# A change to a kernel

A Trainium2 kernel in Tile. Each change is traced through the code before it is run; then its result is given, and at the end why.

## The inputs

From the reference program:

~~~python
D_MODEL = 1024
BATCH = 1
SEQ = 512
DEPTH = 2
N_MIXERS = 2
N_A = (DEPTH + 1) // 2
N_B = DEPTH // 2
HG_HEAD_DIM = 128
HG_HEADS = D_MODEL // HG_HEAD_DIM
HG_DIM = HG_HEADS * HG_HEAD_DIM
HG_CHUNK = 64
D_INNER = 2 * D_MODEL
SSM_HEAD_DIM = 64
SSM_HEADS = D_INNER // SSM_HEAD_DIM
SSM_GROUPS = 8
SSM_HPG = SSM_HEADS // SSM_GROUPS
SSM_STATE = 128
SSM_CONV = 5
SSD_CHUNK = 128
GN = SSM_GROUPS * SSM_STATE
CONV_DIM = D_INNER + 2 * GN
B_PROJ = 2 * D_INNER + 2 * GN + 2 * SSM_HEADS
D_FF = ((8 * D_MODEL // 3 + 255) // 256) * 256
FFN_CONV = 3
EPS = 1e-6
kernel_name = "hgrn2_mamba2_convglu_bidir_hybrid"
_first_inputs = setup_inputs
_narrow_inputs = setup_inputs
~~~

The reference program's inputs, by name, type and shape:

~~~text
x: float32 [1, 512, 1024]
norm1_w: float32 [2, 1024]
norm2_w: float32 [2, 1024]
a_w_in: float32 [1, 1024, 5120]
a_lb_logits: float32 [3, 1024]
a_norm_w: float32 [1, 128]
a_w_out: float32 [1, 1024, 1024]
b_w_in: float32 [1, 1024, 6208]
b_conv_w: float32 [1, 5, 4096]
b_conv_b: float32 [1, 4096]
b_dt_bias: float32 [1, 2, 32]
b_a_log: float32 [1, 2, 32]
b_d_skip: float32 [1, 32]
b_norm_w: float32 [1, 2048]
b_w_out: float32 [1, 2048, 1024]
ffn_w_in: float32 [2, 1024, 5632]
ffn_conv_w: float32 [2, 3, 2816]
ffn_conv_b: float32 [2, 2816]
ffn_w_out: float32 [2, 2816, 1024]
final_norm_w: float32 [1024]
~~~

## The kernel

This version passes the check below.

~~~python
from collections import deque
from contextlib import ExitStack
import concourse.bass as bass
import concourse.tile as tile
from concourse import mybir
from concourse._compat import with_exitstack
from concourse.masks import make_identity
F32 = mybir.dt.float32
F32R = mybir.dt.float32r
I32 = mybir.dt.int32
U8 = mybir.dt.uint8
AF = mybir.ActivationFunctionType
ALU = mybir.AluOpType
PSUM = bass.MemoryType.PSUM
DRAM = bass.MemoryType.DRAM
P = 128
Q = 32
T = 512
NB = T // P
D = 1024
ND = D // P
EPS = 1e-6
HGH = 8
DI = 2048
NG = 8
NH = 32
DFF = 2816
NFF = DFF // P
FHALF = (12, 10)
HEADS = ((66, 136), (90, 170), (133, 209), (169, 250), (213, 292), (248, 315), (293, 353), (314, 368))
HSTEPS = (1, 1, 2, 3, 4, 5, 6, 7, 8.3, 9.5, 10, 11, 12)
MAMBA = [(c[0], int(c[1:])) for c in "p0 z0 p1 z1 p2 z2 o1 p3 o1 z3 o2 p4 z4 o2 p5 z5 o2 p6 z6 p7 z7 o8".split()]
STEPS = (33, 44, 45, 50, 53, 57, 61, 66, 71, 77, 78, 81, 89)
LATE = {0: 18, 3: 2, 5: 3, 6: 3}
DTCOL = 64
SZ = 3
ARTANH = (0.11619523831039165, 0.1085165786592581, 0.14296291676788242, 0.19999850679099573, 0.33333333668798704)
def fl(t):
    return t.rearrange("p a b -> p (a b)")
def view(ap, offset, dims):
    return bass.AP(tensor=ap.tensor, offset=ap.offset + offset, ap=[ap.ap[0], *dims])
@with_exitstack
def tile_trunk(ctx: ExitStack, tc: tile.TileContext, x, norm1_w, norm2_w, a_w_in, a_lb_logits, a_norm_w, a_w_out,
               b_w_in, b_conv_w, b_conv_b, b_dt_bias, b_a_log, b_d_skip, b_norm_w, b_w_out,
               ffn_w_in, ffn_conv_w, ffn_conv_b, ffn_w_out, final_norm_w, out):
    nc = tc.nc
    V, A, G, PE = nc.vector, nc.scalar, nc.gpsimd, nc.tensor
    cst = ctx.enter_context(tc.tile_pool(name="cst", bufs=1))
    wp = ctx.enter_context(tc.tile_pool(name="wp", bufs=2))
    ps = ctx.enter_context(tc.tile_pool(name="ps", bufs=3, space=PSUM))
    dram = ctx.enter_context(tc.tile_pool(name="dram", bufs=1, space=DRAM))
    def proj_ps():
        return ps.tile([P, T], F32, tag="pp", name="pp", bufs=3)
    def misc_ps():
        return ps.tile([P, T], F32, tag="pm", name="pm", bufs=5)
    ident = cst.tile([P, P], F32, name="ident")
    make_identity(nc, ident)
    ones = cst.tile([P, P], F32, name="ones")
    V.memset(ones, 1.0)
    nhalf = cst.tile([P, NB], F32, name="nhalf")
    A.activation(nhalf, ones[:, 0:NB], AF.Copy, scale=-0.5)
    h = [cst.tile([P, T], F32, name=f"h{d}") for d in range(ND)]
    uhi = [cst.tile([P, T], F32R, name=f"uhi{d}") for d in range(ND)]
    ulo = [cst.tile([P, T], F32R, name=f"ulo{d}") for d in range(ND)]
    rbc = cst.tile([P, T], F32, name="rbc")
    ssum = cst.tile([P, T], F32, name="ssum")
    rtok = cst.tile([P, NB], F32, name="rtok")
    masks = {}
    colp = cst.tile([P, 4, P], F32, name="colp")
    coln = cst.tile([P, 16], F32, name="coln")
    dtbias = cst.tile([P, 1], F32, name="dtbias")
    nega = cst.tile([P, 1], F32, name="nega")
    lb = cst.tile([P, 8], F32, name="lb")
    olb = cst.tile([P, 8], F32, name="olb")
    W_N1 = (4, 0)
    def col(w, i):
        return (coln if w[0] == 4 else colp[:, w[0], :])[:, w[1] + i:w[1] + i + 1]
    def pv(p):
        return p.rearrange("p (a b) -> p a b", b=P)
    def bmask(m):
        return m.unsqueeze(1).to_broadcast([P, NB, m.shape[1]])
    plan, ready = deque(), deque()
    def want(key, parts, nk):
        for k0 in range(0, nk, 4):
            plan.append((key, [x[k0 * P:min(nk, k0 + 4) * P] for x in parts]))
    def want_out(key, w_out, k0, nk):
        for c in range(4):
            want((key, c), [w_out[k0 * P:(k0 + nk) * P, c * 256:(c + 1) * 256]], nk)
    def load(parts):
        nk = parts[0].shape[0] // P
        raw = wp.tile([P, 4, 256], F32, tag="raw", name="raw", bufs=3)
        c0 = 0
        for src in parts:
            n = src.shape[1]
            nc.sync.dma_start(raw[:, :nk, c0:c0 + n], src.rearrange("(k p) c -> p k c", p=P))
            c0 += n
        return raw, nk, c0
    def halves(raw, nk, c0):
        hi = wp.tile([P, 4, 256], F32R, tag="whi", name="whi", bufs=4)
        lo = wp.tile([P, 4, 256], F32R, tag="wlo", name="wlo", bufs=4)
        r = raw[:, :nk, :c0]
        A.copy(hi[:, :nk, :c0], r)
        V.tensor_tensor(lo[:, :nk, :c0], r, hi[:, :nk, :c0].bitcast(F32), ALU.subtract)
        return hi, lo
    def fetch(n):
        while plan and len(ready) < n:
            k, parts = plan.popleft()
            ready.append((k, halves(*load(parts))))
    def take(key, ahead=2):
        got = []
        while (ready or plan) and (ready[0][0] if ready else plan[0][0]) == key:
            if not ready:
                k, parts = plan.popleft()
                ready.append((k, halves(*load(parts))))
            got.append(ready.popleft()[1])
        assert got, key
        fetch(ahead)
        def part(i, k, c0, n=P):
            return got[k // 4][i][:, k % 4, c0:c0 + n]
        return part
    def mm3(dst, lhi, llo, rhi, rlo, start, stop):
        PE.matmul(dst, lhi, rhi, start=start, stop=False)
        PE.matmul(dst, lhi, rlo, start=False, stop=False)
        PE.matmul(dst, llo, rhi, start=False, stop=stop)
    def proj_ch(p, w, c0):
        yield from proj_chs([(p, w, c0)])
    def proj_chs(ps):
        for k in range(ND):
            for p, w, c0 in ps:
                mm3(p, w(0, k, c0), w(1, k, c0), uhi[k], ulo[k], k == 0, k == ND - 1)
            if k % 2:
                yield 2 * len(ps)
    def proj_tok(p, w, blks):
        for i, b in enumerate(blks):
            bs = slice(b * P, b * P + P)
            for k in range(ND):
                mm3(p[:, i * 256:(i + 1) * 256], uhi[k][:, bs], ulo[k][:, bs], w(0, k, 0, 256), w(1, k, 0, 256),
                    k == 0, k == ND - 1)
                if k % 4 == 3:
                    yield 2
    def weave(fill, jobs, t=0):
        todo = sorted(((t, i) for i, (_, times) in enumerate(jobs) for t in times), reverse=True)
        for c in fill:
            t += c
            while todo and todo[-1][0] <= t:
                next(jobs[todo.pop()[1]][0], None)
        while todo:
            next(jobs[todo.pop()[1]][0], None)
    def run(g):
        for _ in g:
            pass
    def prep(d, w, tmp):
        split(d, w, h[d])
        squares(d, tmp)
    def split(d, w, src):
        A.activation(uhi[d], src, AF.Copy, scale=col(w, d))
        V.scalar_tensor_tensor(ulo[d], src, col(w, d), uhi[d].bitcast(F32), ALU.mult, ALU.subtract)
    def squares(d, tmp, ts=slice(0, T), add=True):
        if d == 0:
            A.activation(ssum[:, ts], h[d][:, ts], AF.Square)
        else:
            sq = tmp.tile([P, T], F32, tag="pr", name="sq", bufs=2)
            A.activation(sq[:, ts], h[d][:, ts], AF.Square)
            if not add:
                return sq
            V.tensor_tensor(ssum[:, ts], ssum[:, ts], sq[:, ts], ALU.add)
    def stats(tmp, blocks=range(NB), more=()):
        pst = misc_ps()
        for b in blocks:
            for n, s in enumerate((ssum, *more)):
                for j in range(0, P, Q):
                    PE.matmul(pst[j:j + Q, b:b + 1], s[:, b * P + j:b * P + j + Q], ones[:, 0:1],
                              start=n == 0, stop=n == len(more))
        bs = slice(blocks[0], blocks[-1] + 1)
        ms = tmp.tile([P, NB], F32, tag="ms", name="ms", bufs=2)
        V.tensor_scalar(ms[:, bs], pst[:, bs], 1.0 / D, EPS, ALU.mult, ALU.add)
        G.tensor_tensor(rtok[:, bs], ms[:, bs], nhalf[:, bs], ALU.pow)
    def spread(tmp):
        dg = tmp.tile([P, T], F32, tag="pr", name="dg", bufs=2)
        for b in range(NB):
            V.tensor_scalar(dg[:, b * P:(b + 1) * P], ident, rtok[:, b:b + 1], None, ALU.mult)
        pb = misc_ps()
        PE.matmul(pb, ones, dg, start=True, stop=True)
        A.copy(rbc, pb)
    def out_proj(key, yhi, ylo, after):
        nk = len(yhi)
        for c in range(4):
            w = take((key, c))
            for i in range(2):
                d = 2 * c + i
                p = proj_ps()
                for k in range(nk):
                    mm3(p, w(0, k, i * P), w(1, k, i * P), yhi[k], ylo[k], k == 0, k == nk - 1)
                    if k % 2:
                        yield 2
                V.tensor_tensor(h[d], h[d], p, ALU.add)
                if after is not None:
                    after(d)
    w_in = a_w_in[0]
    for j in range(HGH // 2):
        for i in range(5):
            want(("a", j, i), [w_in[:, 1024 * i + 256 * j:1024 * i + 256 * (j + 1)]], ND)
    want_out("ao0", a_w_out[0], 0, 6)
    want_out("ao1", a_w_out[0], 6, 2)
    def want_ffn(l):
        w_in, f = ffn_w_in[l], 0
        for n in FHALF:
            for f0 in range(f, f + n, 2):
                want((l, "g", f0), [w_in[:, f0 * P:f0 * P + 256]], ND)
                want((l, "v", f0), [w_in[:, DFF + f0 * P:DFF + f0 * P + 256]], ND)
            want_out((l, f), ffn_w_out[l], f, n)
            f += n
    want_ffn(0)
    w_in = b_w_in[0]
    nout = 0
    for step in MAMBA:
        g = step[1]
        if step[0] == "p":
            want(("bc", g), [w_in[:, 4096 + P * g:4096 + P * (g + 1)], w_in[:, 5120 + P * g:5120 + P * (g + 1)]], ND)
            if g == 0:
                want("dt", [w_in[:, 6144:6208]] * 2, ND)
            want(("x", g), [w_in[:, 2048 + 256 * g:2048 + 256 * (g + 1)]], ND)
        elif step[0] == "z":
            want(("z", g), [w_in[:, 256 * g:256 * (g + 1)]], ND)
        else:
            for n in range(g):
                k, c = min(nout // 4 * 2, 6), nout % 4
                k1 = min(k + 2, 7)
                want((("bo", k), c), [b_w_out[0][2 * k * P:2 * k1 * P, c * 256:(c + 1) * 256]], 2 * (k1 - k))
                nout += 1
    assert nout == 16
    want_out(("bo", 7), b_w_out[0], 14, 2)
    want_ffn(1)
    xp_ctx = ExitStack()
    ip = xp_ctx.enter_context(tc.tile_pool(name="inp", bufs=1, reuse_waits="tile"))
    xt = ip.tile([P, 4, NB, 256], F32, name="xt")
    rows = ip.tile([P, 4, P], F32, name="rows")
    n1 = ip.tile([16, P], F32, name="n1")
    nc.scalar.dma_start(n1, norm1_w.rearrange("l (d p) -> (l d) p", p=P))
    def load_x(c):
        nc.sync.dma_start(xt[:, c], x[0, :, c * 256:(c + 1) * 256].rearrange("(b p) f -> p b f", p=P))
    def rowload(g, r, src):
        n = src.shape[0]
        nc.sync.dma_start(rows[r:r + n, g, :], src)
        return (g, r)
    load_x(0)
    parts = [plan.popleft()[1] for _ in range(4)]
    raws = [None] * 4
    raws[0] = load(parts[0])
    load_x(1)
    raws[2] = load(parts[2])
    load_x(2)
    load_x(3)
    raws[1] = load(parts[1])
    W_LB = rowload(0, 24, a_lb_logits.rearrange("l (d p) -> (l d) p", p=P))
    W_N2 = rowload(0, 0, norm2_w.rearrange("l (d p) -> (l d) p", p=P))
    W_FN = rowload(0, 16, final_norm_w.rearrange("(d p) -> d p", p=P))
    W_AN = rowload(0, 48, a_norm_w)
    W_BN = rowload(0, 49, b_norm_w.rearrange("l (d p) -> (l d) p", p=P))
    W_CB = rowload(0, 65, b_conv_b.rearrange("l (d p) -> (l d) p", p=P))
    cw = b_conv_w[0].rearrange("k (d p) -> (k d) p", p=P)
    rowload(1, 0, cw[0:P])
    rowload(2, 0, cw[P:160])
    fw = ffn_conv_w.rearrange("l k (d p) -> l (k d) p", p=P)
    W_FW = [rowload(2, 32, fw[0]), rowload(3, 0, fw[1])]
    W_FB = rowload(3, 66, ffn_conv_b.rearrange("l (d p) -> (l d) p", p=P))
    for r in (0, 64):
        nc.sync.dma_start(dtbias[r:r + 64], b_dt_bias[0].rearrange("a (b c) -> (a b) c", c=1))
        nc.sync.dma_start(nega[r:r + 64], b_a_log[0].rearrange("a (b c) -> (a b) c", c=1))
    raws[3] = load(parts[3])
    def convcol(tap, i):
        return colp[:, 1 + tap // 4, (tap % 4) * 32 + i:(tap % 4) * 32 + i + 1]
    def first_masks():
        si = ip.tile([P, P], I32, name="si")
        ti = ip.tile([P, P], I32, name="ti")
        G.iota(si, pattern=[[0, P]], base=0, channel_multiplier=1)
        G.iota(ti, pattern=[[1, P]], base=0, channel_multiplier=0)
        xf = ip.tile([P, Q], F32, name="xf")
        ge = ip.tile([P, Q], F32, name="ge")
        V.tensor_tensor(mU, si, ti, ALU.is_le)
        si, ti = si[:, 0:Q], ti[:, 0:Q]
        V.tensor_tensor(si, si, ti, ALU.bitwise_xor)
        V.tensor_scalar(si, si, Q - 1, None, ALU.bitwise_and)
        V.tensor_copy(xf, si)
        masks[0] = cst.tile([P, Q], U8, name="m0")
        V.tensor_scalar(masks[0], xf, 0.0, None, ALU.is_equal)
        for m in (2, 4, 8, 16):
            masks[m] = cst.tile([P, Q], U8, name=f"m{m}")
            V.tensor_scalar(ge, xf, float(m), None, ALU.is_ge)
            V.scalar_tensor_tensor(masks[m], xf, float(2 * m), ge, ALU.is_lt, ALU.mult)
    def params():
        for g, n in enumerate((97, 128, 98, 110)):
            pt = misc_ps()
            PE.transpose(pt[:, :n], rows[:n, g, :], ident[:n, :n])
            V.tensor_copy(colp[:, g, :n], pt[:, :n])
        l0, l1, l2 = (colp[:, 0, W_LB[1] + 8 * i:W_LB[1] + 8 * i + 8] for i in range(3))
        lmx = ip.tile([P, 8], F32, name="lmx")
        lex = ip.tile([P, 3, 8], F32, name="lex")
        lsm = ip.tile([P, 8], F32, name="lsm")
        V.tensor_tensor(lmx, l0, l1, ALU.max)
        V.tensor_tensor(lmx, lmx, l2, ALU.max)
        for i, l in enumerate((l0, l1, l2)):
            V.tensor_tensor(lex[:, i, :], l, lmx, ALU.subtract)
        yield
        A.activation(fl(lex), fl(lex), AF.Exp)
        A.activation(nega, nega, AF.Exp)
        V.tensor_scalar(nega, nega, -1.0, None, ALU.mult)
        V.tensor_tensor(lsm, lex[:, 0, :], lex[:, 1, :], ALU.add)
        V.tensor_tensor(lsm, lsm, lex[:, 2, :], ALU.add)
        V.reciprocal(lsm, lsm)
        V.tensor_tensor(lb, lex[:, 0, :], lsm, ALU.mult)
        V.tensor_scalar(olb, lb, -1.0, 1.0, ALU.mult, ALU.add)
    px = {}
    def come(*ds):
        for d in ds:
            px[d] = misc_ps()
            for b in range(NB):
                PE.transpose(px[d][:, b * P:(b + 1) * P], xt[:, d // 2, b, (d % 2) * P:(d % 2 + 1) * P], ident)
    def stay(*ds):
        for d in ds:
            V.tensor_copy(h[d], px[d])
    first = [proj_ps(), proj_ps(), proj_ps(), misc_ps()]
    def first_products(t, k0, nk, w):
        for k in range(k0, k0 + nk):
            for i in range(2):
                ws = slice(i * P, (i + 1) * P)
                mm3(first[2 * t + i], w[0][:, k % 4, ws], w[1][:, k % 4, ws], uhi[k], ulo[k], k == 0, k == ND - 1)
    mU = cst.tile([P, P], U8, name="mU")
    with tc.manual_schedule(engines={mybir.EngineType.PE, mybir.EngineType.DVE, mybir.EngineType.Activation}):
        pt = misc_ps()
        for _ in range(16):
            PE.transpose(pt[:, P:2 * P], ident, ident)
        first_masks()
        PE.transpose(pt[:, :16], n1, ident[:16, :16])
        V.tensor_copy(coln, pt[:, :16])
        come(0, 1, 2, 3)
        split(0, W_N1, px[0])
        split(1, W_N1, px[1])
        w = halves(*raws[0])
        first_products(0, 0, 2, w)
        stay(0, 1)
        come(4, 5)
        split(2, W_N1, px[2])
        split(3, W_N1, px[3])
        first_products(0, 2, 2, w)
        stay(2, 3)
        come(6, 7)
        w = halves(*raws[2])
        split(4, W_N1, px[4])
        split(5, W_N1, px[5])
        first_products(1, 0, 4, w)
        stay(4, 5)
        w = halves(*raws[1])
        split(6, W_N1, px[6])
        split(7, W_N1, px[7])
        first_products(0, 4, 4, w)
        stay(6, 7)
        w = halves(*raws[3])
        fetch(2)
        sq = ip.tile([P, 4, 256], F32, name="sq")
        sqs = ip.tile([P, NB], F32, name="sqs")
        for b in range(NB):
            A.activation(sq, xt[:, :, b, :], AF.Square, accum_out=sqs[:, b:b + 1])
        lower = params()
        next(lower)
        first_products(1, 4, 2, w)
        ms = ip.tile([P, NB], F32, name="ms")
        V.tensor_scalar(ms, sqs, 1.0 / D, EPS, ALU.mult, ALU.add)
        G.tensor_tensor(rtok, ms, nhalf, ALU.pow)
        spread(ip)
        run(lower)
        first_products(1, 6, 2, w)
        fetch(4)
    xp_ctx.close()
    def hgrn2():
        st = ExitStack()
        pool = st.enter_context(tc.tile_pool(name="hg", bufs=1, reuse_waits="tile"))
        yhi = [pool.tile([P, T], F32R, name=f"yhi{i}") for i in range(HGH)]
        ylo = [pool.tile([P, T], F32R, name=f"ylo{i}") for i in range(HGH)]
        def t2k(tag, bufs, name=None):
            return pool.tile([P, T], F32, tag=tag, name=name or tag, bufs=bufs)
        heads = {}
        def proj_pair(j):
            q, F = [], []
            if j > 0:
                wq = take(("a", j, 0))
            for i in range(2):
                if j == 0:
                    p = first[i]
                else:
                    p = proj_ps()
                    yield from proj_ch(p, wq, i * P)
                t = t2k("pr", 2)
                V.tensor_tensor(t, p, rbc, ALU.mult)
                s = t2k("sg_", 1)
                A.activation(s, t, AF.Sigmoid)
                q.append(t2k("q", 3))
                V.tensor_tensor(q[i], t, s, ALU.mult)
                F.append(pool.tile([P, 2, T], F32, tag="F", name="F", bufs=2))
            def gate(i, dr, w, p=None):
                if p is None:
                    p = proj_ps()
                    yield from proj_ch(p, w, i * P)
                t = t2k("pr", 2)
                V.tensor_tensor(t, p, rbc, ALU.mult)
                A.activation(t, t, AF.Sigmoid)
                hd = 2 * j + i
                V.tensor_scalar(F[i][:, dr, :], t, olb[:, hd:hd + 1], lb[:, hd:hd + 1], ALU.mult, ALU.add)
            wf = take(("a", j, 1)) if j > 0 else None
            for i in range(2):
                yield from gate(i, 0, wf, first[2 + i] if j == 0 else None)
            wb = take(("a", j, 2))
            for i in range(2):
                yield from gate(i, 1, wb)
            g = []
            v = pool.tile([P, NB, 256], F32, tag="v", name="v", bufs=2)
            for i in range(2):
                heads[2 * j + i] = (q[i], F[i], v, g)
            wv = take(("a", j, 3))
            for c in range(2):
                p = proj_ps()
                yield from proj_tok(p, wv, (2 * c, 2 * c + 1))
                for b in range(2):
                    A.activation(v[:, 2 * c + b, :], p[:, b * 256:(b + 1) * 256], AF.Copy,
                                 scale=rtok[:, 2 * c + b:2 * c + b + 1])
            wg = take(("a", j, 4))
            for i in range(2):
                p = proj_ps()
                yield from proj_ch(p, wg, i * P)
                t = t2k("pr", 2)
                V.tensor_tensor(t, p, rbc, ALU.mult)
                s = t2k("sg_", 1)
                A.activation(s, t, AF.Sigmoid)
                g.append(t2k("g", 3))
                V.tensor_tensor(g[i], t, s, ALU.mult)
        def mix(hd):
            q, F, v, g = heads[hd]
            i = hd % 2
            KF, QB, QF, KB = range(4)
            kq = pool.tile([P, 4, T], F32, tag="kq", name="kq", bufs=2)
            A.activation(kq[:, KF, :], F[:, 0, :], AF.Copy, scale=-1.0, bias=1.0)
            A.activation(kq[:, KB, :], F[:, 1, :], AF.Copy, scale=-1.0, bias=1.0)
            V.tensor_tensor(kq[:, QF, :], q, F[:, 0, :], ALU.mult)
            V.tensor_tensor(kq[:, QB, :], q, F[:, 1, :], ALU.mult)
            at0 = t2k("at0", 2)
            atd = pool.tile([P, NB, Q], F32, tag="atd", name="atd", bufs=2)
            def strips(lhs, rhs, p):
                for b in range(NB):
                    for j in range(0, P, Q):
                        PE.matmul(p[j:j + Q, b * Q:(b + 1) * Q], lhs(b * P + j), rhs(b * P + j), start=True, stop=True)
            def pq(p):
                return p[:, 0:P].rearrange("p (a b) -> p a b", b=Q)
            ks = t2k("km", 2)
            V.tensor_tensor(ks, kq[:, KF, :], kq[:, KB, :], ALU.add)
            p0 = misc_ps()
            strips(lambda o: ks[:, o:o + Q], lambda o: q[:, o:o + Q], p0)
            yield
            tot = F
            m = 1
            while m < P:
                n2 = T // (2 * m)
                pl = misc_ps()
                if m < Q:
                    km = t2k("km", 2)
                    A.copy(km.rearrange("p (a b c) -> p a b c", b=2, c=m),
                           view(kq, 0, [[2 * m, n2], [3 * T + m, 2], [1, m]]))
                    strips(lambda o: km[:, o:o + Q],
                           lambda o: view(kq, T + o, [[2 * m, Q // (2 * m)], [T + m, 2], [1, m]]), pl)
                    if m == 1:
                        A.copy(atd, pq(pl))
                        V.copy_predicated(atd, bmask(masks[0]), pq(p0))
                    else:
                        V.copy_predicated(atd, bmask(masks[m]), pq(pl))
                elif m == Q:
                    half = ((0, KF, QF, Q), (Q, KB, QB, 0), (2 * Q, KF, QF, 3 * Q), (3 * Q, KB, QB, 2 * Q))
                    for b in range(NB):
                        for j, k, r, t in half:
                            PE.matmul(pl[j:j + Q, b * Q:(b + 1) * Q], kq[:, k, b * P + j:b * P + j + Q],
                                      kq[:, r, b * P + t:b * P + t + Q], start=True, stop=True)
                    for j, k, r, t in half:
                        A.copy(pv(at0[j:j + Q])[:, :, t:t + Q], pq(pl)[j:j + Q])
                    for j in range(0, P, Q):
                        V.tensor_copy(pv(at0[j:j + Q])[:, :, j:j + Q], atd[j:j + Q])
                else:
                    for b in range(NB):
                        PE.matmul(pl[0:64, b * P + 64:b * P + 128], kq[:, KF, b * P:b * P + 64],
                                  kq[:, QF, b * P + 64:b * P + 128], start=True, stop=True)
                        PE.matmul(pl[64:128, b * P:b * P + 64], kq[:, KB, b * P + 64:b * P + 128],
                                  kq[:, QB, b * P:b * P + 64], start=True, stop=True)
                    A.copy(pv(at0[0:64])[:, :, 64:128], pv(pl[0:64])[:, :, 64:128])
                    A.copy(pv(at0[64:128])[:, :, 0:64], pv(pl[64:128])[:, :, 0:64])
                w = T // m
                def tv(half):
                    return view(tot, half, [[w, 2], [2, n2], [0, m]])
                qk2 = view(kq, QF * T + m, [[T, 2], [2 * m, n2], [1, m]])
                kq1 = view(kq, 0, [[T, 2], [2 * m, n2], [1, m]])
                V.tensor_tensor(qk2, qk2, tv(0), ALU.mult)
                V.tensor_tensor(kq1, kq1, tv(1), ALU.mult)
                nt = pool.tile([P, 2, n2], F32, tag=f"tot{m}", name=f"tot{m}", bufs=2 if m > 2 else 1)
                V.tensor_tensor(nt, view(tot, 0, [[w, 2], [2, n2]]), view(tot, 1, [[w, 2], [2, n2]]), ALU.mult)
                tot = nt
                m *= 2
                yield
            kt, blocks = [], ((0, 1, 2), (3, 2, 1))
            for a, bl in zip((KF, KB), blocks):
                pl = misc_ps()
                for n, b in enumerate(bl):
                    PE.transpose(pl[:, n * P:(n + 1) * P], kq[:, a, b * P:(b + 1) * P], ident)
                kt.append(pool.tile([P, 3 * P], F32, tag="kt", name="kt", bufs=2))
                A.copy(kt[-1], pl[:, 0:3 * P])
            yield
            states = {}
            for dr, bl in enumerate(blocks):
                pl = misc_ps()
                for n, b in enumerate(bl):
                    PE.matmul(pl[:, n * P:(n + 1) * P], kt[dr][:, n * P:(n + 1) * P], v[:, b, i * P:(i + 1) * P],
                              start=True, stop=True)
                sd = pool.tile([P, 3, P], F32, tag="sd", name="sd", bufs=2)
                A.copy(sd[:, 0, :], pl[:, 0:P])
                for n in (1, 2):
                    V.scalar_tensor_tensor(sd[:, n, :], sd[:, n - 1, :], tot[:, dr, bl[n]:bl[n] + 1],
                                           pl[:, n * P:(n + 1) * P], ALU.mult, ALU.add)
                for n, b in enumerate(bl):
                    states[dr, b + 1 - 2 * dr] = sd[:, n, :]
            yield
            yield
            po = misc_ps()
            for t in range(NB):
                ts = slice(t * P, (t + 1) * P)
                parts = [(at0[:, ts], v[:, t, i * P:(i + 1) * P])]
                parts += [(kq[:, a, ts], states[dr, t]) for dr, a in ((0, QF), (1, QB)) if (dr, t) in states]
                for n, (l, r) in enumerate(parts):
                    PE.matmul(po[:, ts], l, r, start=n == 0, stop=n == len(parts) - 1)
            on = t2k("on", 1)
            ss = pool.tile([P, NB], F32, tag="ss", name="ss", bufs=2)
            for t in range(NB):
                A.activation(on[:, t * P:(t + 1) * P], po[:, t * P:(t + 1) * P], AF.Square, accum_out=ss[:, t:t + 1])
            V.tensor_scalar(ss, ss, 1.0 / P, EPS, ALU.mult, ALU.add)
            rs = pool.tile([P, NB], F32, tag="rs", name="rs", bufs=2)
            G.tensor_tensor(rs, ss, nhalf, ALU.pow)
            for t in range(NB):
                A.activation(on[:, t * P:(t + 1) * P], po[:, t * P:(t + 1) * P], AF.Copy, scale=rs[:, t:t + 1])
            yield
            pt = misc_ps()
            for t in range(NB):
                PE.transpose(pt[:, t * P:(t + 1) * P], on[:, t * P:(t + 1) * P], ident)
            y = t2k("y", 1)
            V.scalar_tensor_tensor(y, pt, col(W_AN, 0), g[i], ALU.mult, ALU.mult)
            A.copy(yhi[hd], y)
            V.tensor_tensor(ylo[hd], y, yhi[hd].bitcast(F32), ALU.subtract)
            yield
        def fill():
            for j in range(HGH // 2):
                yield from proj_pair(j)
            yield from out_proj("ao0", yhi[:6], ylo[:6], None)
        jobs = [(mix(i), [a + (b - a) * f / 13 for f in HSTEPS]) for i, (a, b) in enumerate(HEADS)]
        with tc.manual_schedule(engines={mybir.EngineType.PE}):
            weave(fill(), jobs, 32)
        run(out_proj("ao1", yhi[6:], ylo[6:], lambda d: prep(d, (W_N2[0], W_N2[1]), pool)))
        stats(pool)
        spread(pool)
        st.close()
    def ffn(l, last, fin):
        st = ExitStack()
        pool = st.enter_context(tc.tile_pool(name="ffn", bufs=1, reuse_waits="tile"))
        gp = [pool.tile([P, T + 2], F32, name=f"gp{i}") for i in range(2)]
        for g in gp:
            V.memset(g[:, 0:1], 0.0)
            V.memset(g[:, T + 1:T + 2], 0.0)
        def gate(f, p):
            g = gp[f % 2]
            V.tensor_tensor(g[:, 1:T + 1], p, rbc, ALU.mult)
            c = pool.tile([P, T], F32, tag="c", name="c", bufs=2)
            A.activation(c, g[:, 0:T], AF.Identity, scale=col(W_FW[l], f), bias=col(W_FB, l * NFF + f))
            for k in (1, 2):
                V.scalar_tensor_tensor(c, g[:, k:k + T], col(W_FW[l], k * NFF + f), c, ALU.mult, ALU.add)
            s = pool.tile([P, T], F32, tag="s", name="s", bufs=3)
            A.activation(s, c, AF.Silu)
            V.tensor_tensor(s, s, rbc, ALU.mult)
            return s
        def val(s, p):
            V.tensor_tensor(s, s, p, ALU.mult)
            yh = pool.tile([P, T], F32R, tag="yh", name="yh", bufs=13)
            yl = pool.tile([P, T], F32R, tag="yl", name="yl", bufs=13)
            A.copy(yh, s)
            V.tensor_tensor(yl, s, yh.bitcast(F32), ALU.subtract)
            return yh, yl
        def proj(w, i):
            p = proj_ps()
            run(proj_ch(p, w, i * P))
            return p
        f = 0
        for n, out_fn in zip(FHALF, (lambda key, yh, yl, pool: run(out_proj(key, yh, yl, None)), last)):
            ys = []
            f0 = f
            while f < f0 + n:
                wg = take((l, "g", f))
                if f == 0:
                    wv = take((l, "v", f))
                    pg, pv = [proj_ps(), proj_ps()], [misc_ps(), misc_ps()]
                    run(proj_chs([(p, w, i * P) for pair, w in ((pg, wg), (pv, wv)) for i, p in enumerate(pair)]))
                    gs = [gate(f + i, pg[i]) for i in range(2)]
                else:
                    gs = [gate(f + i, proj(wg, i)) for i in range(2)]
                    wv = take((l, "v", f))
                    pv = [None, None]
                for i in range(2):
                    ys.append(val(gs[i], proj(wv, i) if pv[i] is None else pv[i]))
                f += 2
            out_fn((l, f0), [y[0] for y in ys], [y[1] for y in ys], pool)
        if fin is not None:
            fin(pool)
        st.close()
    def mamba():
        st = ExitStack()
        pool = st.enter_context(tc.tile_pool(name="mb", bufs=1, reuse_waits="tile"))
        NR = 2 * NH
        H = T // 2
        def t2k(tag, bufs):
            return pool.tile([P, T], F32, tag=tag, name=tag, bufs=bufs)
        col_t = pool.tile([P, NB, NR], F32, name="col_t")
        ec_t = pool.tile([P, NB, NR], F32, name="ec_t")
        dec_t = pool.tile([P, NB, NR], F32, name="dec_t")
        dt_t = pool.tile([P, NB, NR], F32, name="dt_t")
        al_b = pool.tile([P, NR, NB], F32, name="al_b")
        dsk = pool.tile([P, NH], F32, name="dsk")
        ac_d = dram.tile([NR, T], F32, name="ac_d")
        al_d = dram.tile([NR, NB], F32, name="al_d")
        nc.gpsimd.dma_start(dsk, b_d_skip.to_broadcast([P, NH]))
        xp = [pool.tile([P, T + 4], F32, name=f"xp{i}") for i in range(2)]
        for t in xp:
            V.memset(t[:, 0:2], 0.0)
            V.memset(t[:, T + 2:T + 4], 0.0)
        def conv(p, i, ch, tag, bufs):
            t = xp[i % 2]
            V.tensor_tensor(t[:, 2:T + 2], p, rbc, ALU.mult)
            c = t2k(tag, bufs)
            A.activation(c, t[:, 0:T], AF.Identity, scale=convcol(0, ch), bias=col(W_CB, ch))
            for k in range(1, 5):
                V.scalar_tensor_tensor(c, t[:, k:k + T], convcol(k, ch), c, ALU.mult, ALU.add)
            A.activation(c, c, AF.Silu)
            return c
        def r128(tag, bufs=2):
            return t2k(tag, bufs)[:, 0:H]
        def steps(x1):
            bias, na = dtbias, nega
            e, s, s2, acc = r128("sz", SZ), r128("th", 1), r128("pr"), r128("E1")
            V.tensor_scalar(x1, x1, bias, None, ALU.add)
            A.activation(e, x1, AF.Abs)
            A.activation(e, e, AF.Exp, scale=-1.0)
            V.tensor_scalar(s, e, 2.0, None, ALU.add)
            V.reciprocal(s, s)
            V.tensor_tensor(s, s, e, ALU.mult)
            V.tensor_tensor(s2, s, s, ALU.mult)
            V.tensor_scalar(acc, s2, ARTANH[0], None, ALU.mult)
            for k in ARTANH[1:]:
                V.scalar_tensor_tensor(acc, acc, k, s2, ALU.add, ALU.mult)
            V.scalar_tensor_tensor(s, acc, 1.0, s, ALU.add, ALU.mult)
            V.tensor_scalar(x1, x1, 0.0, None, ALU.max)
            dt = r128("E0")
            V.scalar_tensor_tensor(dt, s, 2.0, x1, ALU.mult, ALU.add)
            la, cu = r128("R", 4), r128("R", 4)
            V.tensor_scalar(la, dt, na, None, ALU.mult)
            V.tensor_scalar(e, dt, 1e-38, None, ALU.max)
            A.activation(e, e, AF.Ln)
            al = pool.tile([P, 2], F32, name="al")
            for r0 in range(0, P, NR):
                fw, bw = slice(r0, r0 + NH), slice(r0 + NH, r0 + NR)
                for b in range(2):
                    bs = slice(b * P, (b + 1) * P)
                    V.tensor_tensor_scan(cu[fw, bs], ones[fw], la[fw, bs], 0.0, ALU.mult, ALU.add)
                    rev = [[-1, P]]
                    V.tensor_tensor_scan(view(cu[bw], b * P + P - 1, rev), ones[bw], view(la[bw], b * P + P - 1, rev),
                                         0.0, ALU.mult, ALU.add)
                V.tensor_copy(al[fw], view(cu[fw], P - 1, [[P, 2]]))
                V.tensor_copy(al[bw], view(cu[bw], 0, [[P, 2]]))
            for i in range(2):
                nc.sync.dma_start(ac_d[:, i * H:(i + 1) * H], cu[i * NR:(i + 1) * NR])
                nc.sync.dma_start(al_d[:, 2 * i:2 * i + 2], al[i * NR:(i + 1) * NR])
            nc.sync.dma_start(al_b, al_d.rearrange("(o a) b -> o a b", o=1).to_broadcast([P, NR, NB]))
            V.tensor_tensor(e, e, cu, ALU.subtract)
            yield
            for src, dst, fn in ((cu, ec_t, AF.Exp), (e, col_t, AF.Copy), (dt, dt_t, AF.Copy)):
                pt = misc_ps()
                for b in range(2):
                    PE.transpose(pt[:, b * P:(b + 1) * P], src[:, b * P:(b + 1) * P], ident)
                A.activation(dst.rearrange("p (i b) r -> p b i r", b=2),
                             pt[:, 0:T // 2].rearrange("p (b i r) -> p b i r", b=2, r=NR), fn)
            V.tensor_tensor(dec_t, col_t, al_b.rearrange("p r b -> p b r"), ALU.add)
            A.activation(fl(dec_t), fl(dec_t), AF.Exp)
            A.activation(fl(al_b), fl(al_b), AF.Exp)
        groups = {}
        def proj_group(g):
            wbc = take(("bc", g))
            r = []
            pd = None
            for i, (tag, bufs, ch) in enumerate((("sb", 1, 16 + g), ("sc", 2, 24 + g))):
                p = proj_ps()
                if g == 0 and i == 0:
                    pd = proj_ps()
                    wd = take("dt")
                    yield from proj_chs([(p, wbc, 0), (pd, wd, 0)])
                else:
                    yield from proj_ch(p, wbc, i * P)
                r.append(conv(p, i, ch, tag, bufs))
                if pd is not None and i == 0:
                    x1 = r128("cb", 1)
                    for n in range(2):
                        rs = slice(n * NR, (n + 1) * NR)
                        hs = slice(n * H, (n + 1) * H)
                        V.tensor_tensor(x1[rs], pd[rs, hs], rbc[rs, hs], ALU.mult)
            wx = take(("x", g))
            for i in range(2):
                p = proj_ps()
                yield from proj_ch(p, wx, i * P)
                r.append(conv(p, i, 2 * g + i, "sx", 2))
                if g == 0 and i == 0:
                    step0 = steps(x1)
                    next(step0)
                    groups["steps"] = step0
            z = []
            groups[g] = (*r, z)
        def proj_z(g):
            z = groups[g][4]
            wz = take(("z", g))
            for c in range(2):
                p = proj_ps()
                yield from proj_tok(p, wz, (2 * c, 2 * c + 1))
                z.append(t2k("sz", SZ))
                for b in range(2):
                    bs = slice(b * 256, (b + 1) * 256)
                    A.activation(z[c][:, bs], p[:, bs], AF.Silu, scale=rtok[:, 2 * c + b:2 * c + b + 1])
        def h4(ap):
            return ap.rearrange("p n (h e) -> p n h e", e=64)
        def mix(g):
            sb, sc, sx0, sx1, z = groups[g]
            hs = 4 * g
            b_t = pool.tile([P, NB, P], F32, tag="bt", name="bt", bufs=1)
            pt = misc_ps()
            for b in range(NB):
                PE.transpose(pt[:, b * P:(b + 1) * P], sb[:, b * P:(b + 1) * P], ident)
            A.copy(fl(b_t), pt)
            pcb = misc_ps()
            for b in range(NB):
                bs = slice(b * P, (b + 1) * P)
                PE.matmul(pcb[:, bs], sb[:, bs], sc[:, bs], start=True, stop=True)
            cb = t2k("cb", 1)
            A.copy(cb, pcb)
            yield
            x_t = pool.tile([P, NB, 256], F32, tag="xt", name="xt", bufs=1)
            for c in range(2):
                pt = misc_ps()
                for b in range(2):
                    for i, sx in enumerate((sx0, sx1)):
                        o = b * 256 + i * P
                        tb = 2 * c + b
                        PE.transpose(pt[:, o:o + P], sx[:, tb * P:(tb + 1) * P], ident)
                A.copy(fl(x_t[:, 2 * c:2 * c + 2, :]), pt)
            yield
            def hv(t, c0, n, dr):
                return t[:, c0:c0 + n, dr * NH + hs:dr * NH + hs + 4].unsqueeze(3).to_broadcast([P, n, 4, 64])
            def weights(j):
                hd = hs + j
                e2 = []
                for dr in range(2):
                    r = t2k("R", 4)
                    nc.sync.dma_start(r, ac_d[dr * NH + hd:dr * NH + hd + 1, :].to_broadcast([P, T]))
                    e = t2k(f"E{dr}", 2)
                    for b in range(NB):
                        bs = slice(b * P, (b + 1) * P)
                        A.activation(e[:, bs], r[:, bs], AF.Identity, bias=col_t[:, b, dr * NH + hd:dr * NH + hd + 1])
                    e2.append(e)
                V.copy_predicated(pv(e2[1]), bmask(mU), pv(e2[0]))
                A.activation(e2[1], e2[1], AF.Exp)
                V.tensor_tensor(e2[0], e2[1], cb, ALU.mult)
                return e2[0]
            ws = []
            xds = []
            for dr in range(2):
                xd = pool.tile([P, 3, 256], F32, tag="xd", name="xd", bufs=2)
                V.tensor_tensor(h4(xd), h4(x_t[:, dr:dr + 3, :]), hv(dec_t, dr, 3, dr), ALU.mult)
                xds.append(xd)
            hin = []
            for dr in range(2):
                yield
                hi = pool.tile([P, 3, 256], F32, tag=f"hin{dr}", name="hin", bufs=1)
                pa, pb = misc_ps(), misc_ps()
                order = (0, 1, 2) if dr == 0 else (2, 1, 0)
                dsts = (pa[:, 0:256], pa[:, 256:512], pb[:, 0:256])
                for dst, c in zip(dsts, order):
                    PE.matmul(dst, b_t[:, dr + c, :], xds[dr][:, c, :], start=True, stop=True)
                for n, c in enumerate(order):
                    dst = dsts[n]
                    if n == 0:
                        A.copy(hi[:, c, :], dst)
                    else:
                        prev = order[n - 1]
                        r0 = dr * NH + hs
                        e = al_b[:, r0:r0 + 4, dr + c].unsqueeze(2).to_broadcast([P, 4, 64])
                        V.tensor_tensor(hi[:, c, :].rearrange("p (h e) -> p h e", e=64),
                                        hi[:, prev, :].rearrange("p (h e) -> p h e", e=64), e, ALU.mult)
                        V.tensor_tensor(hi[:, c, :], hi[:, c, :], dst, ALU.add)
                hin.append(hi)
                ws.append(weights(dr))
            cd = pool.tile([P, NB], F32, tag="cd", name="cd", bufs=2)
            th = t2k("th", 1)
            for b in range(NB):
                bs = slice(b * P, (b + 1) * P)
                V.scalar_tensor_tensor(th[:, bs], cb[:, bs], 1.0, ident, ALU.mult, ALU.mult, accum_out=cd[:, b:b + 1])
            dx = pool.tile([P, NB, 4], F32, tag="dx", name="dx", bufs=2)
            V.tensor_tensor(dx, dt_t[:, :, NH + hs:NH + hs + 4], cd.unsqueeze(2).to_broadcast([P, NB, 4]), ALU.mult)
            V.tensor_tensor(dx, dx, dsk[:, hs:hs + 4].unsqueeze(1).to_broadcast([P, NB, 4]), ALU.add)
            y = pool.tile([P, NB, 256], F32, tag="y", name="y", bufs=1)
            V.tensor_tensor(h4(y), h4(x_t), dx.unsqueeze(3).to_broadcast([P, NB, 4, 64]), ALU.mult)
            py = [misc_ps(), misc_ps()]
            for j in range(4):
                yield
                w = ws[j]
                for b in range(NB):
                    o = (b % 2) * 256 + j * 64
                    for i in (0, 64):
                        PE.matmul(py[b // 2][i:i + 64, o:o + 64], w[:, b * P + i:b * P + i + 64],
                                  x_t[:, b, j * 64:(j + 1) * 64], start=True, stop=True)
                dr, c0 = j // 2, 2 * (j % 2)
                cs = [c for c in range(c0, c0 + 2) if (c > 0 if dr == 0 else c < NB - 1)]
                po = misc_ps()
                for i, c in enumerate(cs):
                    PE.matmul(po[:, i * 256:(i + 1) * 256], sc[:, c * P:(c + 1) * P],
                              hin[dr][:, c - 1 if dr == 0 else c, :], start=True, stop=True)
                k = len(cs)
                t = t2k("pr", 2)
                tv = t.rearrange("p (n f) -> p n f", f=256)[:, 0:k, :]
                V.tensor_tensor(h4(tv), h4(po.rearrange("p (n f) -> p n f", f=256)[:, 0:k, :]),
                                hv(ec_t, cs[0], k, dr), ALU.mult)
                V.tensor_tensor(y[:, cs[0]:cs[0] + k, :], y[:, cs[0]:cs[0] + k, :], tv, ALU.add)
                if j < 2:
                    ws.append(weights(j + 2))
            ss = pool.tile([P, NB], F32, tag="ss", name="ss", bufs=2)
            for c in range(2):
                yv = fl(y[:, 2 * c:2 * c + 2, :])
                V.tensor_tensor(yv, yv, py[c], ALU.add)
                V.tensor_tensor(yv, yv, z[c], ALU.mult)
                for b in range(2):
                    bs = slice(b * 256, (b + 1) * 256)
                    A.activation(z[c][:, bs], yv[:, bs], AF.Square, accum_out=ss[:, 2 * c + b:2 * c + b + 1])
            V.tensor_scalar(ss, ss, 1.0 / 256, EPS, ALU.mult, ALU.add)
            rs = pool.tile([P, NB], F32, tag="rs", name="rs", bufs=2)
            G.tensor_tensor(rs, ss, nhalf, ALU.pow)
            for b in range(NB):
                A.activation(y[:, b, :], y[:, b, :], AF.Copy, scale=rs[:, b:b + 1])
            yield
            yield
            yield
            yield
            yhi, ylo = [], []
            for i in range(2):
                yhi.append(pool.tile([P, T], F32R, tag="yh", name="yh", bufs=6))
                ylo.append(pool.tile([P, T], F32R, tag="yl", name="yl", bufs=6))
                pt = misc_ps()
                for b in range(NB):
                    PE.transpose(pt[:, b * P:(b + 1) * P], y[:, b, i * P:(i + 1) * P], ident)
                n = col(W_BN, 2 * g + i)
                A.activation(yhi[i], pt, AF.Copy, scale=n)
                V.scalar_tensor_tensor(ylo[i], pt, n, yhi[i].bitcast(F32), ALU.mult, ALU.subtract)
            ys[g] = (yhi, ylo)
            yield
        ys = {}
        def out_part(g0, g1, after):
            return out_proj(("bo", g0), [y for g in range(g0, g1) for y in ys[g][0]],
                            [y for g in range(g0, g1) for y in ys[g][1]], after)
        def outs():
            for k in (0, 2, 4):
                yield from out_part(k, k + 2, None)
            yield from out_part(6, 7, None)
        out_work = outs()
        def fill():
            done = 0
            for kind, g in MAMBA:
                if kind == "p":
                    yield from proj_group(g)
                elif kind == "z":
                    yield from proj_z(g)
                else:
                    done += g
                    while out_at[0] < out_units(done):
                        c = next(out_work)
                        out_at[0] += c
                        yield c
            yield from out_work
        def out_units(n):
            return 8 * min(n, 12) + 4 * max(n - 12, 0)
        out_at = [0]
        def step_columns():
            run(groups["steps"])
            yield
        jobs, t, nout = [(step_columns(), [DTCOL])], 0, 0
        for kind, g in MAMBA:
            if kind == "p":
                if g == 0:
                    t += 8
                jobs.append((mix(g), [t + LATE.get(g, 0) + o for o in STEPS]))
                t += 32
            elif kind == "z":
                t += 16
            else:
                t += out_units(nout + g) - out_units(nout)
                nout += g
        with tc.manual_schedule(engines={mybir.EngineType.PE}):
            weave(fill(), jobs)
        run(out_part(7, 8, lambda d: prep(d, (W_N2[0], W_N2[1] + 8), pool)))
        stats(pool)
        spread(pool)
        st.close()
    def last_out(key, yhi, ylo, pool):
        o = [pool.tile([P, D], F32, tag="o", name="o", bufs=NB) for _ in range(NB)]
        nk, po = len(yhi), [None]
        def finish(d, p, ts, blocks):
            V.tensor_tensor(h[d][:, ts], h[d][:, ts], p[:, ts], ALU.add)
            sq = squares(d, pool, ts, d < ND - 1)
            A.activation(h[d][:, ts], h[d][:, ts], AF.Copy, scale=col(W_FN, d))
            to = po[0]
            yield
            if d == ND - 1:
                stats(pool, blocks, (sq,))
            for b in blocks:
                PE.transpose(to[b][:, d % 4 * P:(d % 4 + 1) * P], h[d][:, b * P:(b + 1) * P], ident)
            if d == ND // 2 - 1:
                for b in blocks:
                    A.copy(o[b][:, 0:D // 2], to[b])
            if d == ND - 1:
                lo, hi = slice(0, D // 2), slice(D // 2, D)
                for b in blocks:
                    r = rtok[:, b:b + 1]
                    V.tensor_scalar(o[b][:, lo], o[b][:, lo], r, None, ALU.mult)
                    A.activation(o[b][:, hi], to[b], AF.Copy, scale=r)
                    for ds in (lo, hi):
                        nc.sync.dma_start(out[0, b * P:(b + 1) * P, ds], o[b][:, ds])
        left = iter(())
        with tc.manual_schedule(engines={mybir.EngineType.PE}):
            for c in range(4):
                w = take((key, c))
                if c % 2 == 0:
                    po = [[misc_ps() for _ in range(NB)]]
                for n in range(1 if c < 3 else 2):
                    blocks = range(NB) if c < 3 else range(2 * n, 2 * n + 2)
                    ts = slice(blocks[0] * P, (blocks[-1] + 1) * P)
                    for i in range(2):
                        p = proj_ps()
                        for k in range(nk):
                            mm3(p[:, ts], w(0, k, i * P), w(1, k, i * P), yhi[k][:, ts], ylo[k][:, ts],
                                k == 0, k == nk - 1)
                            if k == nk // 2:
                                run(left)
                        left = finish(2 * c + i, p, ts, blocks)
                        next(left)
            run(left)
    def next_stats(pool):
        stats(pool)
        spread(pool)
    hgrn2()
    ffn(0, lambda key, yh, yl, pool: run(out_proj(key, yh, yl, lambda d: prep(d, (W_N1[0], W_N1[1] + 8), pool))), next_stats)
    mamba()
    ffn(1, last_out, None)
_INS = ['x', 'norm1_w', 'norm2_w', 'a_w_in', 'a_lb_logits', 'a_norm_w', 'a_w_out', 'b_w_in', 'b_conv_w', 'b_conv_b',
        'b_dt_bias', 'b_a_log', 'b_d_skip', 'b_norm_w', 'b_w_out', 'ffn_w_in', 'ffn_conv_w', 'ffn_conv_b',
        'ffn_w_out', 'final_norm_w']
_OUTS = [((1, 512, 1024), 'float32')]
def kernel(**inputs):
    import numpy as _np
    import concourse.bacc as _bacc
    import concourse.tile as _tile
    from concourse import mybir as _mybir
    from concourse.bass_utils import run_bass_kernel_spmd as _run
    nc = _bacc.Bacc("TRN2", target_bir_lowering=False, num_devices=1)
    arrays, args = {}, []
    for name in _INS:
        a = _np.ascontiguousarray(inputs[name])
        arrays[f"in_{name}_dram"] = a
        args.append(nc.dram_tensor(f"in_{name}_dram", a.shape, _mybir.dt.from_np(a.dtype), kind="ExternalInput").ap())
    for i, (shape, dtype) in enumerate(_OUTS):
        dt = _mybir.dt.from_np(_np.dtype(dtype))
        args.append(nc.dram_tensor(f"out_{i}_dram", shape, dt, kind="ExternalOutput").ap())
    with _tile.TileContext(nc) as tc:
        tile_trunk(tc, *args)
    r = _run(nc, [arrays], core_ids=[0])
    got = tuple(r.results[0][f"out_{i}_dram"] for i in range(len(_OUTS)))
    return got[0]
~~~

## The check

Each version is built for the chip and then run in the instruction-level simulator with its race detector on. The run must end, and the outputs must be finite and agree with the reference within bounds. A version can fail by a data race, a semaphore race, a deadlock, NaN or inf, wrong values, a read of memory that it has not written, or a refusal by the build. The simulator fills memory that was never written with NaN and refuses most reads of bytes that still belong to an earlier tile. Tile gives a tile its slot at its first write; tiles of one tag take their slots in the order in which the code first writes them, while other ready work may be reordered; a deadlock over slots is found when the kernel is built.

## Change 1, to the kernel above

~~~diff
--- before.py
+++ after.py
@@ -30,7 +30,7 @@
 HEADS = ((66, 136), (90, 170), (133, 209), (169, 250), (213, 292), (248, 315), (293, 353), (314, 368))
 HSTEPS = (1, 1, 2, 3, 4, 5, 6, 7, 8.3, 9.5, 10, 11, 12)
 MAMBA = [(c[0], int(c[1:])) for c in "p0 z0 p1 z1 p2 z2 o1 p3 o1 z3 o2 p4 z4 o2 p5 z5 o2 p6 z6 p7 z7 o8".split()]
-STEPS = (33, 44, 45, 50, 53, 57, 61, 66, 71, 77, 78, 81, 89)
+STEPS = (33, 44, 45, 50, 55, 60, 66, 81, 89)
 LATE = {0: 18, 3: 2, 5: 3, 6: 3}
 DTCOL = 64
 SZ = 3
@@ -657,7 +657,7 @@
                 V.scalar_tensor_tensor(acc, acc, k, s2, ALU.add, ALU.mult)
             V.scalar_tensor_tensor(s, acc, 1.0, s, ALU.add, ALU.mult)
             V.tensor_scalar(x1, x1, 0.0, None, ALU.max)
-            dt = r128("E0")
+            dt = r128("E0", 5)
             V.scalar_tensor_tensor(dt, s, 2.0, x1, ALU.mult, ALU.add)
             la, cu = r128("R", 4), r128("R", 4)
             V.tensor_scalar(la, dt, na, None, ALU.mult)
@@ -765,7 +765,7 @@
                 for dr in range(2):
                     r = t2k("R", 4)
                     nc.sync.dma_start(r, ac_d[dr * NH + hd:dr * NH + hd + 1, :].to_broadcast([P, T]))
-                    e = t2k(f"E{dr}", 2)
+                    e = t2k(f"E{dr}", (5, 2)[dr])
                     for b in range(NB):
                         bs = slice(b * P, (b + 1) * P)
                         A.activation(e[:, bs], r[:, bs], AF.Identity, bias=col_t[:, b, dr * NH + hd:dr * NH + hd + 1])
@@ -812,29 +812,29 @@
             V.tensor_tensor(dx, dx, dsk[:, hs:hs + 4].unsqueeze(1).to_broadcast([P, NB, 4]), ALU.add)
             y = pool.tile([P, NB, 256], F32, tag="y", name="y", bufs=1)
             V.tensor_tensor(h4(y), h4(x_t), dx.unsqueeze(3).to_broadcast([P, NB, 4, 64]), ALU.mult)
+            ws += [weights(j) for j in (2, 3)]
+            for dr in range(2):
+                yield
+                for c0 in (0, 2):
+                    cs = [c for c in range(c0, c0 + 2) if (c > 0 if dr == 0 else c < NB - 1)]
+                    po = misc_ps()
+                    for i, c in enumerate(cs):
+                        PE.matmul(po[:, i * 256:(i + 1) * 256], sc[:, c * P:(c + 1) * P],
+                                  hin[dr][:, c - 1 if dr == 0 else c, :], start=True, stop=True)
+                    k = len(cs)
+                    t = t2k("pr", 2)
+                    tv = t.rearrange("p (n f) -> p n f", f=256)[:, 0:k, :]
+                    V.tensor_tensor(h4(tv), h4(po.rearrange("p (n f) -> p n f", f=256)[:, 0:k, :]),
+                                    hv(ec_t, cs[0], k, dr), ALU.mult)
+                    V.tensor_tensor(y[:, cs[0]:cs[0] + k, :], y[:, cs[0]:cs[0] + k, :], tv, ALU.add)
+            yield
             py = [misc_ps(), misc_ps()]
-            for j in range(4):
-                yield
-                w = ws[j]
-                for b in range(NB):
+            for b in range(NB):
+                for j in range(4):
                     o = (b % 2) * 256 + j * 64
                     for i in (0, 64):
-                        PE.matmul(py[b // 2][i:i + 64, o:o + 64], w[:, b * P + i:b * P + i + 64],
+                        PE.matmul(py[b // 2][i:i + 64, o:o + 64], ws[j][:, b * P + i:b * P + i + 64],
                                   x_t[:, b, j * 64:(j + 1) * 64], start=True, stop=True)
-                dr, c0 = j // 2, 2 * (j % 2)
-                cs = [c for c in range(c0, c0 + 2) if (c > 0 if dr == 0 else c < NB - 1)]
-                po = misc_ps()
-                for i, c in enumerate(cs):
-                    PE.matmul(po[:, i * 256:(i + 1) * 256], sc[:, c * P:(c + 1) * P],
-                              hin[dr][:, c - 1 if dr == 0 else c, :], start=True, stop=True)
-                k = len(cs)
-                t = t2k("pr", 2)
-                tv = t.rearrange("p (n f) -> p n f", f=256)[:, 0:k, :]
-                V.tensor_tensor(h4(tv), h4(po.rearrange("p (n f) -> p n f", f=256)[:, 0:k, :]),
-                                hv(ec_t, cs[0], k, dr), ALU.mult)
-                V.tensor_tensor(y[:, cs[0]:cs[0] + k, :], y[:, cs[0]:cs[0] + k, :], tv, ALU.add)
-                if j < 2:
-                    ws.append(weights(j + 2))
             ss = pool.tile([P, NB], F32, tag="ss", name="ss", bufs=2)
             for c in range(2):
                 yv = fl(y[:, 2 * c:2 * c + 2, :])
@@ -848,9 +848,6 @@
             G.tensor_tensor(rs, ss, nhalf, ALU.pow)
             for b in range(NB):
                 A.activation(y[:, b, :], y[:, b, :], AF.Copy, scale=rs[:, b:b + 1])
-            yield
-            yield
-            yield
             yield
             yhi, ylo = [], []
             for i in range(2):
~~~

### Trace

1. The hunks, in order.
   - `STEPS` shrinks from 13 offsets to 9. This moves the times at which segments of mamba's `mix` are woven into the PE stream.
   - `dt = r128("E0", 5)`: tag `E0` goes to 5 slots.
   - `e = t2k(f"E{dr}", (5, 2)[dr])`: `E0` has 5 slots, `E1` keeps 2.
   - In `mix`, weights 2 and 3 move ahead. The state products (`po`, `pr`, `y`) form two segments by `dr`. The `py` products become one later segment reading all `ws[j]` and `x_t`.
   - Three empty `yield`s before the last transposes go.

2. Does the number of yields match `STEPS`? The new `mix` yields after `cb` (1), after `x_t` (2), at the head of each `hin` trip (3, 4), at the head of each state trip (5, 6), before `py` (7), before `yhi` (8) and at the end (9). Nine offsets drive nine `next` calls, so every segment is traced. By call:
   - offset 33: `b_t`, `cb`
   - 44: `x_t`
   - 45: `xds`
   - 50: `hin0`, weights 0
   - 55: `hin1`, weights 1 to 3, `y`
   - 60 and 66: state products
   - 81: `py`, norm
   - 89: transposes.

   The counts agree.

3. Do the `E0` slots suffice? A group takes four `E0` tiles (`return e2[0]`), all read by the `py` matmuls. `dt` takes one at the start, and its readers are in `steps` only. Five slots hold one whole group plus one tile. Both places that name the tag give 5. Each `E1` tile of `weights` dies at the multiply by `cb` in the same call, so 2 slots turn over. `R` dies with its activations. These closures concern one group; overlap between groups is taken in step 6.

4. Are the new operands legal and written? `ws` has entries 0 and 1 from the `hin` loop and 2 and 3 from the list, before any `ws[j]` read. For `dr=0, c0=0`, `cs=[1]` and `hin[0][:,0]`; for `c0=2`, `cs=[2,3]`, indices 1 and 2. For `dr=1`, `cs=[0,1]`, then `[2]`, indices 0 to 2. All lie within the 3-block tile and are written. `y` is written whole before the adds. The `py` matmul outputs are 64 partitions at rows 0 or 64, 64 columns, with start and stop both set, so no partial sum stays open. Over `b` and `j`, offsets 0 to 448 fill both `py` tiles. The reordered sums are the same sums.

5. PSUM: `pm` has 5 slots. A state segment uses two `po` tiles, each freed by its multiply. `py` now takes two tiles only at offset 81, both freed in that segment by the adds into `yv`. The old code kept two across four segments, so pressure here falls. SBUF grows by three 2 KiB `E0` slots, 6 KiB per partition. No total is worked out here.

6. Do segments of adjacent groups still respect the one-slot tags? The start times come from the loop that builds `jobs`.
   - For `p0`, `t` becomes 8 and `LATE[0]` is 18, so mix(0) has base 26.
   - After `p0`, `t=40`; after `z0`, `t=56`. mix(1) has base 56 with no lateness.
   - The distance is 30.

   Times for mix(0): 59, 70, 71, 76, 81, 86, 92, 107, 115. Times for mix(1): 89, 100, 101, 106, 111, 116, 122, 137, 145. `weave` pops `todo` in sorted time order, also when several fall due after one fill step, so mix(1) at 100, 101 and 106 is traced before mix(0) at 107.

7. `x_t` is `tag="xt", name="xt", bufs=1`. mix(0)'s last reads of it are the `py` matmuls, `x_t[:, b, j * 64:(j + 1) * 64]`, traced at 107. mix(1)'s first write is `A.copy(fl(x_t[:, 2 * c:2 * c + 2, :]), pt)`, traced at 100. With one slot, that copy cannot get its slot until the matmuls at 107 have run. Previously the last `x_t` reader of mix(0) was the `j=3` segment at offset 71, time 97, which precedes 100; the margin was 3 units.

8. Is the wait harmless because PE can go ahead to 107? The weave sits in `with tc.manual_schedule(engines={mybir.EngineType.PE}):`, so PE keeps the traced order; the Trainium skill's tensor-engine page also says matmuls start and complete in program order. Between 100 and 107 stand mix(1)'s PE instructions at 106: `PE.matmul(dst, b_t[:, dr + c, :], xds[dr][:, c, :], ...)`. Its operand `xd` is written by `V.tensor_tensor(h4(xd), h4(x_t[:, dr:dr + 3, :]), ...)` at 101, which reads mix(1)'s `x_t`. The chain is:
   - the PE matmul at 106 needs `xd`;
   - `xd` needs `x_t` of group 1;
   - that needs the slot of `x_t` of group 0;
   - that slot is freed by the PE matmuls at 107, which stand behind 106 on the same queue.

   The chain closes on itself. Reordering ACT or DVE work does not open it, since each link is data or the slot, and the PE link is fixed.

9. Other single-slot tags at the same pair. `cb` of mix(1) is written at 89, and mix(0)'s last readers, `weights` and `th`, are traced at 81, so that is clear. `bt` is last read at 81, before 89. `hin` is last read at 92, before 106. `y` of mix(1) is first written in the segment at 111 while mix(0)'s transposes stand at 115. No PE instruction between 111 and 115 needs the new `y`, so that wait resolves. `E0` tiles of mix(0) are freed only at 107, but weights 0 of mix(1) at 106 can take the fifth slot.

10. Later pairs: bases 56 and 104 are 48 apart, so the new `x_t` copy comes at 148, after mix(1)'s `py` at 137. Only the 0-to-1 pair, brought together by `LATE[0]`, has the inversion.

11. Weighed: arithmetic, PSUM use and yield counts hold. The cycle over the single `xt` slot follows from fixed times and a fixed PE order, so it holds on every schedule. It should appear when the build allocates slots, ahead of any numeric result. The forecast is a deadlock.

Verdict before the run: it deadlocks (chance of passing: 4 in 100).

### Result

The version deadlocked.

~~~text
DeadlockException: Deadlock detected!
Tile xt_7566 (needed by I-7572, InstTensorCopy from kernel.py::758) is waiting for a slot of tag 'xt' (without tag= or offset=, a tile's tag is its name) of pool 'mb' (bufs=1); all of that tag's slots are held by xt_7229.
Tile E0_7738 (needed by I-7739, InstActivation from kernel.py::771) is waiting for a slot of tag 'E0' (without tag= or offset=, a tile's tag is its name) of pool 'mb' (bufs=5); all of that tag's slots are held by E0_7298, E0_7353, E0_7381, E0_7398, E0_7642.
Tile sz_7607 (needed by I-7608, InstActivation from kernel.py::732) is waiting for a slot of tag 'sz' (without tag= or offset=, a tile's tag is its name) of pool 'mb' (bufs=3); all of that tag's slots are held by sz_7081, sz_7133, sz_7538.
Tile whi_7870 (needed by I-7872, InstTensorCopy from kernel.py::102) is waiting for a slot of tag 'whi' (without tag= or offset=, a tile's tag is its name) of pool 'wp' (bufs=4); all of that tag's slots are held by whi_7453, whi_7460, whi_7612, whi_7618.
Tile raw_7963 (needed by I-7964, InstDMACopy from kernel.py::95) is waiting for a slot of tag 'raw' (without tag= or offset=, a tile's tag is its name) of pool 'wp' (bufs=3); all of that tag's slots are held by raw_7868, raw_7874, raw_7957.
Tile R_8198 (needed by I-8199, InstDMACopy from kernel.py::767) is waiting for a slot of tag 'R' (without tag= or offset=, a tile's tag is its name) of pool 'mb' (bufs=4); all of that tag's slots are held by R_7736, R_7764, R_7781, R_7788.
Tile E1_7790 (needed by I-7791, InstActivation from kernel.py::771) is waiting for a slot of tag 'E1' (without tag= or offset=, a tile's tag is its name) of pool 'mb' (bufs=2); all of that tag's slots are held by E1_7745, E1_7773.
If the tiles on a line above must be live at the same time, raise bufs= for their tag or give some of them another tag.
  line 980, in kernel: with _tile.TileContext(nc) as tc:
~~~

## Trying a fix

Steps 7 and 8 found this. The first line's `xt_7566` is the group 1 copy at 100; its holder `xt_7229` is group 0's, read at 107. A repair must put offset 81 below 74; a second 4 KiB `xt` slot would cost more SBUF.

~~~diff
--- before.py
+++ after.py
@@ -31,5 +31,5 @@
 HSTEPS = (1, 1, 2, 3, 4, 5, 6, 7, 8.3, 9.5, 10, 11, 12)
 MAMBA = [(c[0], int(c[1:])) for c in "p0 z0 p1 z1 p2 z2 o1 p3 o1 z3 o2 p4 z4 o2 p5 z5 o2 p6 z6 p7 z7 o8".split()]
-STEPS = (33, 44, 45, 50, 55, 60, 66, 81, 89)
+STEPS = (33, 44, 45, 50, 55, 60, 66, 71, 89)
 LATE = {0: 18, 3: 2, 5: 3, 6: 3}
 DTCOL = 64
~~~

Group 0's `py` matmuls and norm move to 97, before group 1's `x_t` at 100 and its second `sz` tile near 104. They still follow `weights` at 81 and the state products at 92. The `E0` tiles are freed before 106. Other groups lie at least 45 apart, so none inverts. In the mamba phase SBUF adds up to roughly 201 KiB per partition against about 208 usable, which is tight but sufficient. An uncounted wait is the remaining risk. Chance of passing: 90 in 100.

The patched version passed the check.

The run confirms that the new eighth offset clears the check; the patched version was not run on a chip. The patch cures the fault and gives up some delay before `py` and the norm. "must put offset 81 below 74" is too strict: at 74 the tie at 100 goes to group 0's lower job index, and the printed cycle needs `py` only ahead of 106. A second `xt` slot is another place, untested.

## Why change 1 failed

The deciding rule is in the code: under `tc.manual_schedule(engines={mybir.EngineType.PE})` the PE order is fixed, so the last PE reader of a tile in a one-slot tag has to come before any PE instruction that depends on that tag's next tile. Before the change, the j = 3 segment at offset 71 kept this order for `x_t`.

On a chip. The build stops while the instructions are being ordered, so no program exists and nothing reaches a chip.

The trace in hindsight. The forecast was right. Step 8 decided it, with the times of steps 6 and 7: 100, 101, 106 and 107 recount correctly, as do the old 97 and its margin of 3.

Step 10 worked out only the pair 56 and 104. Recounted over the whole `MAMBA` list, the bases are 26, 56, 104, 162, 232, 299, 363 and 408. The smallest later gap is 45, above the 81 - 44 = 37 below which the inversion appears, so its claim stands.

Step 5 left the space total open. The patched version keeps the five `E0` slots and passes, which settles that 6 KiB of growth. Step 9's fifth `E0` slot agrees with E0_7642 in the message.

To carry over. When work is moved to a later offset in a woven schedule with a fixed PE order, compare, for the closest pair of jobs, the last PE read of each tile with the first write of the tile that takes over its slot and with the first PE instruction that depends on that write. In a one-slot tag that is the next tile; in a tag with more slots it can be a later one. Include lateness terms such as `LATE[0]`, because they set which pair is closest.
